# A change to a kernel

A Trainium2 kernel in raw Bass. Each change is traced through the code before it is run; then its result is given, and at the end why.

## The inputs

From the reference program:

~~~python
D_MODEL = 1024
BATCH = 1
SEQ = 256
DEPTH = 2
N_MIXERS = 2
N_SELF_HEADS = 12
N_MEM_HEADS = 4
HEAD_DIM = 64
SELF_WIDTH = N_SELF_HEADS * HEAD_DIM
MEM_WIDTH = N_MEM_HEADS * HEAD_DIM
MIX_WIDTH = SELF_WIDTH + MEM_WIDTH
N_MEM = 256
D_FF = -(-8 * D_MODEL // (3 * 256)) * 256
FOX_Q_BLOCK = 128
MOBA_BLOCK = 256
MOBA_TOPK = 3
MOBA_Q_CHUNK = 32
N_FOX_LAYERS = (DEPTH + 1) // 2
N_MOBA_LAYERS = DEPTH // 2
FOX_PROJ = 3 * SELF_WIDTH + N_SELF_HEADS + MEM_WIDTH
MOBA_PROJ = 3 * SELF_WIDTH + MEM_WIDTH
NEG = -1e30
RMS_EPS = 1e-6
DEPTH_2 = 1
CHUNK = 64
Q_BLOCK = 128
EPS = 1e-6
MLA_HEADS = 8
QK_NOPE = 64
QK_ROPE = 32
QK_HEAD = QK_NOPE + QK_ROPE
V_HEAD = 64
Q_LORA = 256
KV_LORA = 128
ROPE_THETA = 10000.0
LRU_WIDTH = 1024
LRU_BLOCKS = 8
LRU_BW = LRU_WIDTH // LRU_BLOCKS
CONV_WIDTH = 4
LRU_C = 8.0
PEER_HEADS = 8
N_KEYS = 128
N_EXPERTS = N_KEYS * N_KEYS
PEER_DKEY = 256
PEER_HALF = PEER_DKEY // 2
PEER_TOPK = 16
TOKEN_BLOCK = 128
_drawn_inputs = setup_inputs
def setup_inputs(seed=0):
    out = dict(first_inputs(seed))
    for name, value in second_inputs(seed + 1).items():
        if name != "x":
            out[name + "_2"] = value
    return out
def setup_inputs(seed=0):
    import zlib
    import numpy as np
    out = dict(_drawn_inputs(seed))
    spreads = {}
    factors = {'norm_mix': 3.374,
     'norm_mem': 8.0,
     'b_ada_2': 2.693,
     'norm1_g_2': 8.0,
     'q_a_norm_g_2': 8.0,
     'kv_a_norm_g_2': 8.0,
     'q_norm_g_2': 8.0,
     'k_norm_g_2': 8.0,
     'conv_b_2': 5.206,
     'b_rg_2': 30.474,
     'b_ig_2': 21.498,
     'norm2_g_2': 44.634}
    for name, (base, spread) in spreads.items():
        noise = np.random.default_rng([zlib.crc32(name.encode()), seed]).standard_normal(out[name].shape)
        drawn = base * np.exp(spread * noise) if base else spread * noise
        out[name] = __import__('jax').numpy.asarray(drawn.astype(out[name].dtype))
    for name, factor in factors.items():
        out[name] = (out[name] * factor).astype(out[name].dtype)
    return out
~~~

## The kernel

This version passes the check below. Parts that the changes do not touch are left out, as marked.

~~~python
from contextlib import ExitStack
import numpy as np
import concourse.bass as bass
from concourse import mybir
P = 128
T = 256
NB = T // P
D = 1024
KC = D // P
FF = 2816
NF = FF // P
HEADS = 12
ITEMS = 32
DH = 64
QKH = 96
# ... lines 16 to 40 left out
FUSED = (("qm", 0, 0), ("qm", 1, 1), ("q", 0, 1), ("k", 0, 1), ("v", 0, 1), ("v", 1, 0),
# ... lines 42 to 49 left out
WARM = 6
# ... lines 51 to 56 left out
    for layer in range(2):
# ... lines 58 to 124 left out
def two_blocks(nc, wstream, x_t, mem_t, cols, const, head_gains, c_rows, positions, w_krope, w_uq, w_ukv,
               w_rg, w_ig, sub_keys, w_ada, expert_u, expert_v, out):
    with ExitStack() as ctx:
# ... lines 128 to 132 left out
        def sem(name):
            return ctx.enter_context(nc.semaphore(name))
        ring = sb("ring", [P, RING * D])
        X = sb("X", [P, KC, T])
        X2L, = beneath("x2_lo", [P, 1, KC, T])
        XN = sb("XN", [P, KC, T])
# ... lines 139 to 161 left out
        XH, XL = beneath("x_split", [P, 2, KC, T])
# ... lines 163 to 167 left out
        ada = sb("ada", [P, 2 * D])
        FH, FL = beneath("product_split", [P, 2, 2, T])
        soft = sb("soft", [P, 12 * T])
# ... lines 171 to 177 stand in the diff
        latw = sb("latw", [P, 2 * MH * QKH + MH * 128])
        splits = early_splits
        con = sb("con", [P, N_CONST])
# ... lines 181 to 192 left out
        RS = sb("RS", [P, T])
# ... lines 194 to 247 left out
        def colv(name, c=0):
            return col[:, COLS[name] + c:COLS[name] + c + 1]
        PS = ctx.enter_context(nc.psum_tensor("PS", [P, 8, 512], F32))
# ... lines 251 to 256 left out
        xh_ready, xl_ready = sem("xh_ready"), sem("xl_ready")
# ... lines 258 to 265 left out
        x_updated = sem("x_updated")
        tile_for = {"act": sem("tile_for_act"), "vec": sem("tile_for_vec"), "res": sem("tile_for_residual"),
                    "std": sem("sum_for_std")}
        took = {"act": sem("act_took"), "vec": sem("vec_took"), "res": x_updated, "std": sem("std_ready")}
        residual_squared, summed = sem("residual_squared"), sem("summed")
        squared, normed, mem_normed = sem("squared"), sem("normed"), sem("mem_normed")
# ... lines 272 to 278 left out
            sem("sums_set"), sem("pair_sums"), sem("root"), sem("mean_ready"), sem("diag_set"), sem("spread"), sem("rs_copied"))
        rope_hi, rope_lo = sem("rope_hi"), sem("rope_lo")
# ... lines 281 to 286 stand in the diff
        lora_normed = sem("lora_normed")
        hsq_ready, hstd_ready, qk_normed = sem("hsq_ready"), sem("hstd_ready"), sem("qk_normed")
# ... lines 289 to 303 left out
        def counts():
            awaited, made = {}, {}
            def due(s, k=1):
                awaited[s.name] = awaited.get(s.name, 0) + k
                return awaited[s.name]
            def one(s, k=1):
                made[s.name] = made.get(s.name, 0) + k
                return 1
            def own(s):
                return made[s.name]
# ... lines 314 to 326 left out
        group_base = [0, 16, 32]
        MEM_GROUPS = 4
# ... lines 329 to 334 stand in the diff
            return HL[:, pair, :] if layer < 2 else MEMH[:, 4 + pair, :]
        def keys_of(pair, b):
# ... lines 337 to 345 left out
        def _(sp):
            order = stream_order()
            def unit_rows(a, i=None):
                if i is None:
# ... lines 350 to 395 left out
        def _(gp):
# ... lines 397 to 420 left out
            def v_row(i):
                n, k = i // EXPK, i % EXPK
                if i == 4 or i == 6:
                    gp.wait_ge(took["act"], QUERIES_FROM + 3 * i // 2)
# ... lines 425 to 435 left out
        def _(pe):
            due, one, own = counts()
            free = {}
            made = {"act": 0, "vec": 0, "res": 0, "std": 0}
            unit = [0]
            def begin(bank):
                if bank in free:
                    pe.wait_ge(*free[bank])
# ... lines 444 to 453 left out
            def tile_T(bank, by, src, waits=None):
                begin(bank)
                w = next_unit()
                for k in range(KC):
                    if waits is not None:
                        pe.wait_ge(waits, due(waits))
# ... lines 460 to 462 left out
                mm.then_inc(tile_for[by], handed(bank, by))
            def split_T(out, u, i, xh, xl, hi_waits=None, lo_waits=None):
                pe.wait_ge(hi_ready, u + 1 if i is None else i * RING + (u + 1))
                for k in range(KC):
                    if hi_waits is not None:
# ... lines 468 to 471 left out
                pe.wait_ge(units_begun, u + 1 if i is None else i * RING + (u + 1))
                for k in range(KC):
                    pe.matmul(out, lo_of(u)[:, k * P:(k + 1) * P], xh[:, k, :], start=False, stop=False)
                for k in range(KC):
                    if lo_waits is not None:
# ... lines 477 to 479 left out
            def proj(bank, u, x, waits=(None, None)):
                begin(bank)
                mm = split_T(PS[:, bank, 0:T], u, None, x[0], x[1], *waits)
# ... lines 483 to 508 left out
            def chunk_sum(bank):
                pe.wait_ge(summed, due(summed, KC - 1))
                begin(bank)
                pe.matmul(PS[:, bank, 0:T], ones[:, 0:P], SQ[:, 0, :], start=True, stop=True).then_inc(
                    tile_for["std"], handed(bank, "std"))
            def keep_busy(times, bank=6):
                for _ in range(times):
                    pe.matmul(PS[:, bank, 0:T], ident, ones, start=True, stop=True)
            def transpose_tile(bank, by, parts):
# ... lines 518 to 520 left out
                mm.then_inc(tile_for[by], handed(bank, by))
            def group_scores(layer, g):
                pair, b = groups[layer][g]
                nk, base = keys_of(pair, b), group_base[layer]
                if g % 2 == 0:
                    pe.wait_ge(took["act"], pair_taken[layer, pair])
# ... lines 527 to 588 left out
            def first_block(layer):
# ... lines 590 to 602 left out
                fresh = (xh_ready, xl_ready)
                if layer == 0:
                    proj(bank["gate", 0], at + 4, x, fresh)
                    fresh = (None, None)
                before, earlier = None, None
                if layer == 0:
                    pe.wait_ge(const_loaded, 16)
                for s, (kind, c, _) in enumerate(FUSED[:-KC]):
# ... lines 611 to 613 left out
                    else:
                        proj(bank[kind, c], u, x, fresh)
                        fresh = (None, None)
# ... lines 617 to 624 left out
                    if layer == 0 and (kind, c) == ("v", 0):
                        pe.wait_ge(fcum_ready, due(fcum_ready))
                        begin(FQ_BANK)
# ... lines 628 to 630 left out
                    attend(layer, group_at[s], before, earlier)
                    before, earlier = group_at[s], before
                out_at = FUSED_AT[layer] + len(FUSED) - KC
                for c in range(HELD):
                    u, s = out_at + c, len(FUSED) - KC + c
                    begin(bank["wo", c])
# ... lines 637 to 639 left out
                    attend(layer, group_at[s], before, earlier)
                    before, earlier = group_at[s], before
                pe.wait_ge(heads_lo, base + 14)
                for c in range(HELD):
                    if c == HELD - 1:
                        group_values(layer, earlier)
# ... lines 646 to 649 left out
                    mm.then_inc(tile_for["res"], handed(bank["wo", c], "res"))
                for c in range(HELD, KC):
                    u = out_at + c
# ... lines 653 to 672 stand in the diff
                    pe.wait_ge(hi_ready, u + 1 if i is None else i * RING + (u + 1))
                    pe.wait_ge(units_begun, u + 1 if i is None else i * RING + (u + 1))
                    for o in range(KC):
                        out_o = PS[:, 4 + o // 2, (o % 2) * T:(o % 2 + 1) * T]
                        whi, wlo = (w[:, o * P:(o + 1) * P] for w in (hi_of(u), lo_of(u)))
                        mm = pe.matmul(out_o, whi, FH[:, par, :], start=first and o % 2 == 0, stop=False,
# ... lines 679 to 681 left out
                        pe.matmul(out_o, wlo, FH[:, par, :], start=False, stop=False, skip_group_check=True)
                        mm = pe.matmul(out_o, whi, FL[:, par, :], start=False, stop=last, skip_group_check=True)
                        if last and o % 2 and o < KC - 1:
                            mm.then_inc(down_part, 1)
                    mm.then_inc(down_done, 1)
# ... lines 687 to 692 stand in the diff
                    for m in range(2):
                        gate_up(i * 2 + (m + 2), m, u + 3 * m, i, True)
                        down(i * 2 + (m + 1), 1 - m, u + 3 * m + 2, i)
# ... lines 696 to 698 left out
                for bank in range(4):
                    free[bank] = (ff_ready, base + NF)
                made["res"] += KC
# ... lines 702 to 709 left out
            norm_sum(3, XN, KC, units=start_units)
# ... lines 711 to 715 left out
            begin(3)
# ... lines 717 to 723 left out
            keep_busy(2)
            for a in range(2):
                pe.wait_ge(diag_set, a + 1)
                begin(2 - a)
                pe.matmul(PS[:, 2 - a, 0:T], ones[:, 0:P], DG[:, 0:T] if a == 0 else DG[:, T:2 * T],
                          start=True, stop=True).then_inc(spread, 1)
            free[3] = (diag_set, 2)
            free[2] = (normed, 5 * KC)
            free[1] = (rs_copied, 1)
            keep_busy(2)
            x2 = (X2H, X2L)
            proj(bank["lat", 0], LAT_AT, x2, (xh_ready, xl_ready))
            for c in range(1, 3):
                proj(bank["lat", c], LAT_AT + c, x2)
            begin(bank["kr", 0])
# ... lines 739 to 757 left out
            for b in range(NB):
                for g in range(2):
                    at = bank["uq", 2 * b + g]
                    begin(at)
# ... lines 762 to 781 left out
            before, earlier = None, None
            for c in range(16):
# ... lines 784 to 793 left out
                before, earlier = now, before
            pe.wait_ge(heads_lo, group_base[2] + len(groups[2]))
            for j in range(4):
                u = WA_AT + j
                for o in range(2):
                    at = bank["wa", 2 * j + o]
                    begin(at)
# ... lines 801 to 803 left out
                    for q, (w, low) in enumerate(((hi_of(u), 0), (lo_of(u), 0), (hi_of(u), 4))):
# ... lines 805 to 810 left out
            for c in range(KC):
                at, u = bank["wl", c], WL_AT + c
                begin(at)
                mm = split_T(PS[:, at, 0:T], u, None, RECH, RECL, *((rech_ready, recl_ready) if c == 0 else (None, None)))
                mm.then_inc(tile_for["vec"], handed(at, "vec"))
            for c in range(KC):
                at, u = bank["wo", c], WO2_AT + c
                begin(at)
                mm = split_T(PS[:, at, 0:T], u, None, YH, YL, *((yh_ready, yl_ready) if c == 0 else (None, None)))
                mm.then_inc(tile_for["res"], handed(at, "res"))
            unit[0] = SPLIT_UNITS
            keep_busy(3, 7)
            chunk_sum(6)
            keep_busy(WARM, 7)
            due(normed, 5 * KC)
            def key_scores(h, bank):
                begin(bank)
                for b in range(NB):
                    for q in range(2):
                        j = 2 * h + q
# ... lines 831 to 833 left out
            def query(j):
                at = 2 + j % 2
                begin(at)
# ... lines 837 to 843 left out
                for k in range(KC):
                    if j == 0:
                        pe.wait_ge(normed, due(normed))
                    mm = pe.matmul(PS[:, at, 0:T], w[:, k * P:(k + 1) * P], XN[:, k, :], start=(k == 0), stop=(k == KC - 1))
                mm.then_inc(tile_for["act"], handed(at, "act"))
            def scores_of(h):
                if h == 0:
                    pe.wait_ge(keys_loaded, 16)
                pe.wait_ge(took["act"], made["act"])
# ... lines 853 to 901 left out
        def _(act):
# ... lines 903 to 905 left out
            act.dma_start(X[:], x_t).then_inc(x_loaded, 16)
# ... lines 907 to 914 left out
            def std(bank, width, dst=RS):
                act.wait_ge(tile_for["std"], due(tile_for["std"]))
                act.activation(dst[:], PS[:, bank, 0:T], ACT.Sqrt, bias=EPS, scale=1.0 / width).then_inc(took["std"], 1)
            def split_hi(u, i=None):
# ... lines 919 to 921 left out
                act.wait_ge(unit_landed[u % RING], v if i is None else i * 16 + v)
                if u >= SPLITS:
                    act.wait_ge(split_begun, u - 1 if i is None else i * RING + (u - 1))
                act.activation(hi_of(u), raw(u), ACT.Copy).then_inc(hi_ready, 1)
            def chunks_hi(dst, src, s, done, chunks=range(KC)):
                for c in chunks:
                    act.wait_ge(s, due(s))
                    act.activation(dst[:, c, :], src[:, c, :], ACT.Copy).then_inc(done, 1)
            def take(dst, src, func=ACT.Copy, **kw):
                act.wait_ge(tile_for["act"], due(tile_for["act"]))
                act.activation(dst, src, func, **kw).then_inc(took["act"], one(took["act"]))
            def group_exps(layer, g):
                pair, b = groups[layer][g]
                nk, base = keys_of(pair, b), group_base[layer]
                act.wait_ge(rowmax, base + g + 1)
                if g >= 2:
                    act.wait_ge(pt_ready, base + g - 1)
                src, dst = score_banks(nk) if pair >= 6 else two(SC, g, nk), two(PR, g, nk)
                for hh in range(2):
                    a = 2 * (g % 2) + hh
                    e = act.activation(dst[:, hh, :], src[:, hh, :], ACT.Exp, bias=nmax[:, a:a + 1],
                                       accum_out=ssum[:, a:a + 1])
                e.then_inc(exp_done, 1)
            def group_turned(layer, g):
                pair, b = groups[layer][g]
                nk, base = keys_of(pair, b), group_base[layer]
                act.wait_ge(pt_ready, base + g + 1)
                if g >= 2:
                    act.wait_ge(pv_done, base + g - 1)
                act.activation(two(PT, g, nk), halves(6, nk), ACT.Copy).then_inc(pt_copied, 1)
            def group_heads(layer, g):
                pair, b = groups[layer][g]
                act.wait_ge(pv_done, group_base[layer] + g + 1)
                act.activation(HH[:, pair, b * P:(b + 1) * P], PS[:, 7, 0:P], ACT.Copy).then_inc(heads_ready, 1)
            def forget_gate():
                act.wait_ge(took["act"], own(took["act"]))
                act.activation(FG[:], FY[:], ACT.Abs).then_inc(act_step, one(act_step))
                act.wait_ge(act_step, own(act_step))
                act.activation(FG[:], FG[:], ACT.Exp, scale=-1.0).then_inc(act_step, one(act_step))
                act.wait_ge(lam_ready, 1)
                act.activation(spl[:, 1, :], spl[:, 0, :], ACT.Exp, scale=-1.0).then_inc(act_step, one(act_step))
# ... lines 963 to 965 left out
            def first_block(layer):
# ... lines 967 to 977 left out
                if layer == 0:
                    chunks_hi(XH, XN, normed, xh_ready)
                take(KT[:, 7, :], tile("km", 1))
                split_hi(at + 4)
                if layer:
                    chunks_hi(XH, XN, normed, xh_ready)
                take(V[:, :, 768:D], value_tile("vm", 1))
                split_hi(at + 5)
                if layer == 0:
                    split_hi(at + 6)
# ... lines 988 to 1000 stand in the diff
                        take(QT[:, c, :], tile("q", c), scale=DH ** -0.5)
                    elif kind == "qm":
                        take(QT[:, 6 + c, :], tile("qm", c), scale=DH ** -0.5)
# ... lines 1004 to 1007 left out
                    before, earlier, earliest = group_at[s], before, earlier
                out_at = FUSED_AT[layer] + len(FUSED) - KC
                for c in range(HELD):
                    if before is not None:
                        group_exps(layer, before)
                    group_turned(layer, earlier)
                    if earliest is not None:
# ... lines 1015 to 1017 left out
                    before, earlier, earliest = group_at[len(FUSED) - KC + c], before, earlier
                group_heads(layer, earliest)
                group_turned(layer, earlier)
                group_heads(layer, earlier)
                split_hi(out_at + HELD)
                early_table(ACT.Sqrt)
                for c in range(KC):
# ... lines 1025 to 1040 stand in the diff
                        act.wait_ge(down_done, f + (base - 1))
                    act.activation(FH[:, par, :], FA[:, par, :], ACT.Copy).then_inc(fh_ready, 1)
                u = LAYER_AT[layer] + PROJ_UNITS[layer]
                if layer == 0:
                    act.wait_ge(setup_loaded, 16 * 4)
                    act.activation(cs, cs, ACT.Silu).then_inc(c_ready, 1)
                else:
                    act.activation(WKRH, wkr[:, :, :], ACT.Copy).then_inc(rope_hi, 1)
                    early_table(ACT.Silu)
# ... lines 1050 to 1098 left out
            act.activation(roots[:, 0, :], PS[:, 3, 0:2 * NB].rearrange("p (b j) -> p b j", b=NB)[:, :, 0], ACT.Sqrt,
                           bias=EPS, scale=1.0 / D).then_inc(root, 1)
            act.wait_ge(mean_ready, 1)
            act.activation(roots[:, 3, :], roots[:, 2, :], ACT.Sqrt, bias=EPS, scale=1.0 / D).then_inc(root, 1)
            for c in range(KC):
                act.wait_ge(normed, due(normed))
                act.activation(X2H[:, c, :], XN[:, c, :], ACT.Identity, bias=mod[:, c:c + 1]).then_inc(xh_ready, 1)
            split_hi(LAT_AT + 2)
            act.wait_ge(spread, 2)
            act.activation(RS[:], PS[:, 1, 0:T], ACT.Copy).then_inc(rs_copied, 1)
# ... lines 1109 to 1113 left out
            act.wait_ge(took["act"], own(took["act"]))
            squares(HT, chunks=3)
            for c in range(KC):
# ... lines 1117 to 1120 left out
                act.activation(LX[:, c, 3:3 + T], PS[:, bank["lx", c], 0:T], ACT.Copy).then_inc(took["act"], one(took["act"]))
# ... lines 1122 to 1132 left out
            for b in range(NB):
                for g in range(2):
# ... lines 1135 to 1138 left out
                    act.activation(V[:, b, g * T:(g + 1) * T].rearrange("p (h e) -> p h e", h=4),
                                            src[:, :, NOPE:P], ACT.Copy).then_inc(took["act"], one(took["act"]))
            act.wait_ge(took["act"], own(took["act"]))
            act.activation(soft[:, 0:768], QKN[:, 0, :], ACT.Square).then_inc(qk_squared, 1)
            for c in range(KC):
# ... lines 1144 to 1149 left out
                if c == 5:
                    for q in range(4):
                        act.wait_ge(hsq_ready, due(hsq_ready))
                        act.activation(hs8[:, q, 8:16], hs8[:, q, 0:8], ACT.Sqrt, bias=EPS,
                                       scale=1.0 / QKH).then_inc(hstd_ready, 1)
            for c in range(KC):
                act.wait_ge(tile_for["act"], due(tile_for["act"]))
                act.activation(SQ[:, c, :], PS[:, bank["lru", c], 0:T], ACT.Sigmoid, bias=colv("b_rg", c))
                act.activation(MEM[:, c, :], PS[:, bank["lru", c], T:2 * T], ACT.Sigmoid,
                               bias=colv("b_ig", c)).then_inc(took["act"], one(took["act"]))
            act.wait_ge(took["act"], own(took["act"]))
            act.wait_ge(sp_ready, due(sp_ready))
            def decays(chunks):
                for c in chunks:
                    act.activation(TH[:, c, :], SQ[:, c, :], ACT.Tanh, scale=spl[:, 2, c:c + 1])
                    act.activation(SQ[:, c, :], SQ[:, c, :], ACT.Exp,
# ... lines 1166 to 1180 stand in the diff
                        take((QT if c < 2 else KT)[0:QKH, 4 * g:4 * g + 4, (c % 2) * P:(c % 2 + 1) * P],
                             PS[0:QKH, bank["qk", 2 * c + g], 0:512].rearrange("p (h e) -> p h e", h=4))
                if c == 5:
                    act.wait_ge(one_m_ready, 4)
                    act.activation(TH[:, :, :], TH[:, :, :], ACT.Sqrt).then_inc(root_ready, 1)
                if c >= 9:
                    act.wait_ge(rec_ready, due(rec_ready))
                    act.activation(RECH[:, c - 9, :], XC[:, c - 9, :], ACT.Copy).then_inc(rech_ready, 1)
                now = c - GROUP_FROM if GROUP_FROM <= c < GROUP_FROM + len(groups[2]) else None
                before, earlier, earliest = now, before, earlier
            act.wait_ge(rec_ready, due(rec_ready))
            act.activation(RECH[:, KC - 1, :], XC[:, KC - 1, :], ACT.Copy).then_inc(rech_ready, 1)
            for j in range(4):
                split_hi(WA_AT + j + 2)
            for c in range(KC):
                split_hi(WL_AT + c + 2)
                act.wait_ge(y_ready, due(y_ready))
                act.activation(YH[:, c, :], Y[:, c, :], ACT.Copy).then_inc(yh_ready, 1)
            early_table(ACT.Sqrt)
            for c in range(KC):
                split_hi(WO2_AT + c + 2)
                act.wait_ge(x_updated, due(x_updated))
                act.activation(SQ[:, c, :], X[:, c, :], ACT.Square).then_inc(residual_squared, 1)
            std(6, D)
            for c in range(KC):
                act.wait_ge(scaled, c + 1)
                act.activation(XN[:, c, :], XN[:, c, :], ACT.Identity, bias=mod[:, 24 + c:25 + c]).then_inc(normed, 1)
# ... lines 1208 to 1211 left out
            def exp_best(n):
                par = n % 2
                act.wait_ge(best_ready, n + 1)
                act.activation(gexp[:, par, 0:EXPK], best2[:, par, :], ACT.Exp, bias=gexp[:, par, 17:18],
                               accum_out=gexp[:, par, 16:17]).then_inc(gexp_ready, 1)
            def weight(i):
# ... lines 1218 to 1224 left out
                act.activation(wts[:, s:s + 1], gel[:, s:s + 1], ACT.Copy, scale=prob[:, n % 2, k:k + 1]).then_inc(w_ready, 1)
# ... lines 1226 to 1228 left out
                act.activation(DIAG[:, i % 8, :], ident, ACT.Copy, scale=wts[:, s:s + 1]).then_inc(diag_ready, 1)
# ... lines 1230 to 1251 left out
        def _(ve):
            due, one, own = counts()
            slopes = [2.0 ** (-8.0 * (h + 1) / HEADS) for h in range(HEADS)]
            def invert_rms(dst=RS):
                ve.wait_ge(took["std"], due(took["std"]))
                ve.reciprocal(dst[:], dst[:]).then_inc(vec_step, one(vec_step))
                ve.wait_ge(vec_step, own(vec_step))
# ... lines 1259 to 1264 left out
            def scale_norm(dst, src, gain, rs, done, chunks=range(KC)):
                for c in chunks:
                    ve.scalar_tensor_tensor(dst[:, c, :], src[:, c, :], gain[:, c:c + 1], rs[:],
                                                     ALU.mult, ALU.mult).then_inc(done, one(done))
            def split_lo(u, i=None):
                if u >= SPLIT_UNITS:
                    return
                ve.wait_ge(hi_ready, u + 1 if i is None else i * RING + (u + 1))
                ve.tensor_tensor(lo_of(u), raw(u), hi_of(u).bitcast(F32), ALU.subtract).then_inc(units_begun, 1)
            def chunks_lo(dst, src, hi, ready, done, chunks=range(KC)):
                for c in chunks:
                    ve.wait_ge(ready, due(ready))
                    ve.tensor_tensor(dst[:, c, :], src[:, c, :], hi[:, c, :].bitcast(F32),
                                     ALU.subtract).then_inc(done, one(done))
            def gain(name):
                return col[:, COLS[name]:COLS[name] + 8]
# ... lines 1281 to 1315 left out
            def group_low(layer, g):
                pair, b = groups[layer][g]
                ve.wait_ge(heads_ready, group_base[layer] + g + 1)
                ve.tensor_tensor(low_heads(layer, pair)[:, b * P:(b + 1) * P], PS[:, 7, 0:P],
                                 HH[:, pair, b * P:(b + 1) * P].bitcast(F32), ALU.subtract).then_inc(heads_lo, 1)
            def first_block(layer):
# ... lines 1322 to 1332 left out
                before, earlier, earliest = None, None, None
                for s, (kind, c, _) in enumerate(FUSED[:-KC]):
# ... lines 1335 to 1341 left out
                    if layer == 0 and s == 1:
                        ve.wait_ge(const_loaded, 16)
                        ve.wait_ge(fgate_logs, due(fgate_logs))
                        ve.scalar_tensor_tensor(FY[:], FY[:], 0.0, FG[:], ALU.min, ALU.subtract).then_inc(vec_step, one(vec_step))
# ... lines 1346 to 1354 left out
                    if layer == 0 and (kind, c) == ("v", 1):
                        ve.wait_ge(tile_for["vec"], due(tile_for["vec"]))
                        ve.tensor_copy(FQ[:], PS[:, FQ_BANK, 0:T]).then_inc(took["vec"], one(took["vec"]))
                        ve.wait_ge(took["vec"], own(took["vec"]))
                    if before is not None:
                        group_tops(layer, before)
                    if s:
                        split_lo(FUSED_AT[layer] + s + 1)
                    if before is not None:
                        group_normalise(layer, before)
                    if earliest is not None:
                        group_low(layer, earliest)
                    before, earlier, earliest = group_at[s], before, earlier
                out_at = FUSED_AT[layer] + len(FUSED) - KC
                for c in range(HELD):
                    if before is not None:
                        group_tops(layer, before)
                    if c < HELD - 1:
                        split_lo(out_at + c + 1)
                    if before is not None:
                        group_normalise(layer, before)
                    if earliest is not None:
                        group_low(layer, earliest)
                    before, earlier, earliest = group_at[len(FUSED) - KC + c], before, earlier
                group_low(layer, earliest)
                group_low(layer, earlier)
                split_lo(out_at + HELD)
# ... lines 1382 to 1395 stand in the diff
                ve.tensor_tensor_reduce(w, w, cs, 1.0, 0.0, ALU.mult, ALU.add,
                                        adat[:, s:s + 1]).then_inc(vec_step, 1)
                ve.wait_ge(vec_step, step)
# ... lines 1399 to 1412 stand in the diff
                        ve.wait_ge(down_done, f + (base - 1))
                    ve.tensor_tensor(FL[:, par, :], FA[:, par, :], FH[:, par, :].bitcast(F32),
# ... lines 1415 to 1426 stand in the diff
                split_lo(u + 4)
                if layer == 0:
                    scale_norm(MN, MEM, gain("norm_mem1"), RM, mem_normed, range(0, 4))
                else:
                    trig(0, 0)
                    ve.wait_ge(rope_hi, 1)
# ... lines 1433 to 1438 stand in the diff
                split_lo(u + 6)
                if layer == 0:
                    scale_norm(MN, MEM, gain("norm_mem1"), RM, mem_normed, range(4, KC))
# ... lines 1442 to 1461 left out
                        for m in range(2):
                            looped(u, i, m)
# ... lines 1464 to 1469 stand in the diff
                    split_lo(u + 2)
                    if layer == 0:
                        half = KC // 2 * (f % 2)
                        chunks_lo(MEML, MN, MEMH, mh_ready, ml_ready, range(half, half + KC // 2))
# ... lines 1474 to 1477 left out
                for c in range(KC):
# ... lines 1479 to 1482 left out
                    ve.tensor_tensor(X[:, c, :], X[:, c, :], PS[:, 4 + c // 2, (c % 2) * T:(c % 2 + 1) * T],
                                              ALU.add).then_inc(x_updated, one(x_updated))
                ve.wait_ge(x_updated, own(x_updated))
# ... lines 1486 to 1520 left out
            def conv(chunks):
                for c in chunks:
                    ve.wait_ge(took["act"], LX_TAKEN + c + 1)
# ... lines 1524 to 1535 left out
            def head_scale(s):
# ... lines 1537 to 1559 left out
                ve.tensor_tensor(t1, w[0], w[1], ALU.subtract).then_inc(vec_step, one(vec_step))
# ... lines 1561 to 1581 left out
            ve.scalar_tensor_tensor(gs1[:], mod[:, 8:16], 1.0, gain("norm1"), ALU.add, ALU.mult).then_inc(vec_step, one(vec_step))
            ve.scalar_tensor_tensor(gs2[:], mod[:, 32:40], 1.0, gain("norm2"), ALU.add, ALU.mult).then_inc(vec_step, one(vec_step))
            ve.tensor_scalar(mod[:, 16:24], mod[:, 16:24], 0.5, None, ALU.mult).then_inc(vec_step, one(vec_step))
            ve.wait_ge(vec_step, own(vec_step) - 2)
            ve.tensor_tensor(gsf[:], gs1[:], gain("norm_final"), ALU.mult).then_inc(vec_step, one(vec_step))
# ... lines 1587 to 1603 left out
            for c in range(KC):
                ve.scalar_tensor_tensor(XN[:, c, :], X[:, c, :], gsf[:, c:c + 1], PS[:, 2, 0:T],
                                        ALU.mult, ALU.mult).then_inc(normed, one(normed))
            split_lo(LAT_AT + 2)
            for c in range(KC):
                ve.wait_ge(xh_ready, due(xh_ready))
                ve.scalar_tensor_tensor(X2L[:, c, :], XN[:, c, :], mod[:, c:c + 1], X2H[:, c, :].bitcast(F32),
                                        ALU.add, ALU.subtract).then_inc(xl_ready, one(xl_ready))
# ... lines 1612 to 1635 left out
            for c in range(KC):
                split_lo(GATE2_AT + c + 2)
                if c == 0:
                    ve.wait_ge(took["act"], LATENT_TAKEN)
# ... lines 1640 to 1656 left out
            def recurrence_lo(chunks):
                for q in chunks:
                    ve.wait_ge(rech_ready, due(rech_ready))
                    ve.tensor_tensor(RECL[:, q, :], XC[:, q, :], RECH[:, q, :].bitcast(F32), ALU.subtract).then_inc(recl_ready, 1)
            before, earlier, earliest = None, None, None
            for c in range(16):
# ... lines 1663 to 1672 left out
                if c == 1:
                    ve.wait_ge(took["act"], RGIG_TAKEN)
# ... lines 1675 to 1695 left out
                before, earlier, earliest = now, before, earlier
            split_lo(WA_AT + 1)
            for j in range(4):
# ... lines 1699 to 1701 left out
                for q in range(2 * j, 2 * j + 2):
                    ve.wait_ge(tile_for["vec"], due(tile_for["vec"]))
                    ve.scalar_tensor_tensor(Y[:, q, :], MG[q], 1.0, PS[:, bank["wa", q], 0:T],
                                            ALU.add, ALU.mult).then_inc(took["vec"], one(took["vec"]))
            for c in range(KC):
                ve.wait_ge(tile_for["vec"], due(tile_for["vec"]))
                ve.scalar_tensor_tensor(SC[:, c % 2, :], MG[8 + c], 1.0, PS[:, bank["wl", c], 0:T],
                                        ALU.add, ALU.mult).then_inc(took["vec"], one(took["vec"]))
                ve.wait_ge(took["vec"], own(took["vec"]))
                ve.tensor_tensor(Y[:, c, :], Y[:, c, :], SC[:, c % 2, :], ALU.add).then_inc(y_ready, one(y_ready))
                split_lo(WL_AT + c + 2)
                ve.wait_ge(yh_ready, due(yh_ready))
                ve.tensor_tensor(YL[:, c, :], Y[:, c, :], YH[:, c, :].bitcast(F32), ALU.subtract).then_inc(yl_ready, 1)
            for c in range(KC):
                split_lo(WO2_AT + c + 2)
                ve.wait_ge(tile_for["res"], due(tile_for["res"]))
                ve.scalar_tensor_tensor(X[:, c, :], PS[:, bank["wo", c], 0:T], mod[:, 16 + c:17 + c], X[:, c, :],
                                                 ALU.mult, ALU.add).then_inc(x_updated, one(x_updated))
# ... lines 1720 to 1723 left out
            for c in range(KC):
                ve.scalar_tensor_tensor(XN[:, c, :], X[:, c, :], gs2[:, c:c + 1], RS[:], ALU.mult, ALU.mult).then_inc(scaled, 1)
            def top_part(n, q):
                par = n % 2
# ... lines 1728 to 1768 left out
                elif q == 9:
                    ve.wait_ge(topk_step, own(topk_step))
                    ve.max_index(pos[:, 8:16], best[:, 8:16], CAND2).then_inc(topk_step, one(topk_step))
                    ve.tensor_scalar(gexp[:, par, 17:18], best[:, 0:1], -1.0, None, ALU.mult).then_inc(best_ready, 1)
# ... lines 1773 to 1801 left out
            def probabilities(n):
                par = n % 2
                ve.wait_ge(gexp_ready, n + 1)
                ve.reciprocal(gexp[:, par, 18:19], gexp[:, par, 16:17]).then_inc(topk_step, one(topk_step))
# ... lines 1806 to 1823 left out
            for n in range(2):
                ve.wait_ge(took["act"], QUERIES_FROM + 3 * (n + 1))
                for q in range(EXPK):
                    top_part(n, q)
            for n in range(GROUPS):
# ... lines 1829 to 1832 left out
                for k in range(EXPK):
                    row_dot(n * EXPK + k)
                    if n < 6 and k == 0:
                        ve.wait_ge(took["act"], QUERIES_FROM + 3 * (n + 3))
# ... lines 1837 to 1843 left out
                    if n == 9 and k == 8:
                        ve.wait_ge(took["act"], FINAL_TAKEN)
# ... lines 1846 to 1867 left out
    for layer in range(2):
# ... lines 1869 to 1949 left out
~~~

## The check

Each version is built for the chip and then run in the instruction-level simulator with its race detector on. The run must end, and the outputs must be finite and agree with the reference within bounds. A version can fail by a data race, a semaphore race, a deadlock, NaN or inf, wrong values, a read of memory that it has not written, or a refusal by the build. The simulator fills memory that was never written with NaN and refuses most reads of bytes that still belong to an earlier tile. The race detector takes semaphore waits and drains, with what follows from them, as order. Queue order serves between TensorE's matmuls and transposes, except in the row-tile case below; on another engine it does not order a compute instruction's write after an earlier compute instruction's read, whatever the distance. It also counts as data races, when nothing orders them, two engines on one PSUM bank and 32-partition quadrant, reads included; two matmuls from different row tiles of one tiling mode into one bank and quadrant; and two Pool instructions in which different Q7 cores both read or both write the same 16 partitions, the cores being counted from each operand's start partition. A wait on an engine's compute instruction covers its earlier compute instructions. Most reads of SBUF or PSUM bytes last written under another tensor's name are refused, padding included.

## Change 1, to the kernel above

~~~diff
--- before.py
+++ after.py
@@ -171,7 +171,9 @@
         SC = soft[:, 4 * T:8 * T].rearrange("p (s t) -> p s t", s=4)
         PR = soft[:, 8 * T:12 * T].rearrange("p (s t) -> p s t", s=4)
         PT = soft[:, 0:4 * T].rearrange("p (s t) -> p s t", s=4)
-        SG = SC
+        SG = SC[:, 0:2, :]
+        GS = SC[:, 2:4, :]
+        US = PR[:, 2:4, :]
         start_units = soft[:, 0:P]
         FA = PR
         late_split, = beneath("late_split", [P, 1, 2 * D])
@@ -281,6 +283,7 @@
         rech_ready, recl_ready, yh_ready, yl_ready = sem("rech_ready"), sem("recl_ready"), sem("yh_ready"), sem("yl_ready")
         keys_loaded, scaled = sem("keys_loaded"), sem("scaled")
         krope_set, qk_squared = sem("krope_set"), sem("qk_squared")
+        gate_scaled, up_scaled = sem("gate_scaled"), sem("up_scaled")
         gate_ready, up_ready, silu_done, ff_ready, down_done = (
             sem("gate_ready"), sem("up_ready"), sem("silu_done"), sem("ff_ready"), sem("down_done"))
         c_ready, angle_ready, trig_ready = sem("c_ready"), sem("angle_ready"), sem("trig_ready")
@@ -329,6 +332,8 @@
         mask_base = [-MEM_GROUPS, 12 - MEM_GROUPS, 24]
         group_at = group_steps()
         banks = [tile_banks(0), tile_banks(1), second_banks()]
+        def ff_bank(layer, which, par):
+            return (1 - layer + 2 * which + par) % 4
         def masks_by(layer, g):
             return mask_base[layer] + g + 1
         def low_heads(layer, pair):
@@ -653,20 +658,20 @@
                     begin(bank["wo", c])
                     mm = out_part(bank["wo", c], u, PAIR_ORDER, first=True, last=True, signal=True)
                     mm.then_inc(tile_for["res"], handed(bank["wo", c], "res"))
-                keep_busy(3)
-                chunk_sum(7)
-                keep_busy(WARM)
             def feed_forward(layer):
                 base = NF * layer
-                for by in made:
-                    pe.wait_ge(took[by], made[by])
                 def gate_up(f, par, u, i, waits, fresh=False):
-                    for which, (s, done, bank) in enumerate(((silu_done, gate_ready, par), (ff_ready, up_ready, 2 + par))):
+                    for which, (s, done) in enumerate(((gate_scaled, gate_ready), (up_scaled, up_ready))):
+                        bank = ff_bank(layer, which, par)
                         if waits:
                             pe.wait_ge(s, f + (base - 1))
+                        else:
+                            begin(bank)
                         ready = (xh_ready, xl_ready) if fresh and which == 0 else (None, None)
                         mm = split_T(PS[:, bank, 0:T], u + which, i, XH, XL, *ready)
                         mm.then_inc(done, 1)
+                        if fresh and which == 0:
+                            chunk_sum(7)
                 def down(f, par, u, i, first=False, last=False):
                     pe.wait_ge(fh_ready, f + (base + 1))
                     pe.wait_ge(fl_ready, f + (base + 1))
@@ -687,6 +692,8 @@
                 u = LAYER_AT[layer] + PROJ_UNITS[layer]
                 gate_up(0, 0, u, None, False, fresh=True)
                 gate_up(1, 1, u + 2, None, False)
+                for by in made:
+                    pe.wait_ge(took[by], made[by])
                 down(0, 0, u + 4, None, first=True)
                 u += 5
                 with pe.Fori(0, (NF - 2) // 2) as i:
@@ -988,13 +995,13 @@
                     take(FY[:], tile("gate", 0), ACT.Identity, bias=colv("b_f"))
                 before, earlier, earliest = None, None, None
                 for s, (kind, c, _) in enumerate(FUSED[:-KC]):
+                    if before is not None:
+                        group_exps(layer, before)
+                    if earlier is not None:
+                        group_turned(layer, earlier)
                     if earliest is not None:
                         group_heads(layer, earliest)
-                    if earlier is not None:
-                        group_turned(layer, earlier)
                     split_hi(FUSED_AT[layer] + s + 2)
-                    if before is not None:
-                        group_exps(layer, before)
                     if layer == 0 and s == 0:
                         forget_gate()
                     if kind == "q":
@@ -1025,16 +1032,16 @@
                     if 0 < c < KC - 1:
                         split_hi(out_at + HELD + c)
                     act.wait_ge(x_updated, due(x_updated))
+                    act.activation(XH[:, c, :], X[:, c, :], ACT.Copy, scale=colv(f"norm_ffn{layer}", c)).then_inc(xh_ready, 1)
                     act.activation(SQ[:, c, :], X[:, c, :], ACT.Square).then_inc(residual_squared, 1)
                 std(7, D)
-                chunks_hi(XH, XN, normed, xh_ready)
             def feed_forward(layer):
                 base = NF * layer
                 def silu(f, par, waits):
-                    act.wait_ge(gate_ready, f + (base + 1))
+                    act.wait_ge(gate_scaled, f + (base + 1))
                     if waits:
                         act.wait_ge(ff_ready, f + (base - 1))
-                    act.activation(SG[:, par, :], PS[:, par, 0:T], ACT.Silu).then_inc(silu_done, 1)
+                    act.activation(SG[:, par, :], GS[:, par, :], ACT.Silu).then_inc(silu_done, 1)
                 def product_hi(f, par, waits):
                     act.wait_ge(ff_ready, f + (base + 1))
                     if waits:
@@ -1166,15 +1173,15 @@
                                    scale=spl[:, 3, c:c + 1]).then_inc(decay_ready, one(decay_ready))
             before, earlier, earliest = None, None, None
             for c in range(16):
+                if before is not None:
+                    group_exps(2, before)
+                if earlier is not None:
+                    group_turned(2, earlier)
                 if earliest is not None:
                     group_heads(2, earliest)
-                if earlier is not None:
-                    group_turned(2, earlier)
                 if c < 4:
                     decays((2 * c, 2 * c + 1))
                 split_hi(MERGE_AT + c + 2)
-                if before is not None:
-                    group_exps(2, before)
                 take(MG[c], PS[:, bank["merge", c], 0:T], ACT.Tanh, scale=0.5)
                 if c < 4:
                     for g in range(2):
@@ -1382,14 +1389,15 @@
                 for c in range(KC):
                     ve.wait_ge(tile_for["res"], due(tile_for["res"]))
                     ve.tensor_tensor(X[:, c, :], X[:, c, :], PS[:, bank["wo", c], 0:T], ALU.add).then_inc(x_updated, one(x_updated))
+                    ve.wait_ge(xh_ready, due(xh_ready))
+                    ve.wait_ge(x_updated, own(x_updated))
+                    ve.scalar_tensor_tensor(XL[:, c, :], X[:, c, :], colv(f"norm_ffn{layer}", c), XH[:, c, :].bitcast(F32),
+                                            ALU.mult, ALU.subtract).then_inc(xl_ready, one(xl_ready))
                     if 0 < c < KC - 1:
                         split_lo(out_at + HELD + c)
                     if c:
                         add_square(c - 1)
                 add_square(KC - 1)
-                invert_rms()
-                scale_norm(XN, X, gain(f"norm_ffn{layer}"), RS, normed)
-                chunks_lo(XL, XN, XH, xh_ready, xl_ready)
             def ada_sum(landings, step, j, s):
                 w = ada[:, s * D:(s + 1) * D]
                 ve.wait_ge(ada_landed[s], landings)
@@ -1399,14 +1407,22 @@
                 ve.tensor_copy(mod[:, bass.ds(j, 1)], adat[:, s:s + 1]).then_inc(ada_used, 1)
             def feed_forward(layer):
                 base = NF * layer
+                def scale_gate(f, par, waits):
+                    ve.wait_ge(gate_ready, f + (base + 1))
+                    if waits:
+                        ve.wait_ge(silu_done, f + (base - 1))
+                    ve.tensor_tensor(GS[:, par, :], PS[:, ff_bank(layer, 0, par), 0:T], RS[:], ALU.mult).then_inc(gate_scaled, 1)
                 def product(f, par, waits):
+                    ve.wait_ge(up_ready, f + (base + 1))
+                    if waits:
+                        ve.wait_ge(ff_ready, f + (base - 1))
+                    ve.tensor_tensor(US[:, par, :], PS[:, ff_bank(layer, 1, par), 0:T], RS[:], ALU.mult).then_inc(up_scaled, 1)
+                    ve.wait_ge(up_scaled, f + (base + 1))
                     ve.wait_ge(silu_done, f + (base + 1))
-                    ve.wait_ge(up_ready, f + (base + 1))
                     if waits:
                         ve.wait_ge(fh_ready, f + (base - 1))
                         ve.wait_ge(fl_ready, f + (base - 1))
-                    ve.tensor_tensor(FA[:, par, :], SG[:, par, :], PS[:, 2 + par, 0:T],
-                                     ALU.mult).then_inc(ff_ready, 1)
+                    ve.tensor_tensor(FA[:, par, :], SG[:, par, :], US[:, par, :], ALU.mult).then_inc(ff_ready, 1)
                 def product_lo(f, par, waits):
                     ve.wait_ge(fh_ready, f + (base + 1))
                     if waits:
@@ -1415,12 +1431,15 @@
                                      ALU.subtract).then_inc(fl_ready, 1)
                 def looped(u, i, m):
                     split_lo(u + 3 * m, i)
+                    scale_gate(i * 2 + (m + 2), m, True)
                     split_lo(u + 3 * m + 1, i)
                     product(i * 2 + (m + 2), m, True)
                     product_lo(i * 2 + (m + 2), m, True)
                     split_lo(u + 3 * m + 2, i)
                 u = LAYER_AT[layer] + PROJ_UNITS[layer]
                 split_lo(u + 2)
+                invert_rms()
+                scale_gate(0, 0, False)
                 split_lo(u + 3)
                 product(0, 0, False)
                 product_lo(0, 0, False)
@@ -1433,6 +1452,7 @@
                     ve.tensor_tensor(WKRL, wkr[:, :, :], WKRH.bitcast(F32), ALU.subtract).then_inc(rope_lo, 1)
                     ve.memset(two_sums[:, :, 0], 1.0)
                     ve.tensor_tensor(two_sums[:, :, 1], gain("norm_final"), gain("norm_final"), ALU.mult).then_inc(sums_set, 1)
+                scale_gate(1, 1, False)
                 split_lo(u + 5)
                 product(1, 1, False)
                 product_lo(1, 1, False)
@@ -1464,6 +1484,7 @@
                 u += 3 * (NF - 4)
                 for f in (NF - 2, NF - 1):
                     split_lo(u)
+                    scale_gate(f, f % 2, True)
                     split_lo(u + 1)
                     product(f, f % 2, True)
                     product_lo(f, f % 2, True)
~~~

### Trace

1. Hunks in diff order.
   - `soft` views: SG = SC[0:2], GS = SC[2:4], US = PR[2:4]; FA = PR, used at slots 0 and 1.
   - New semaphores `gate_scaled`, `up_scaled`.
   - `ff_bank(layer, which, par)` picks PSUM banks 0 to 3.
   - TensorE: `keep_busy` calls and `chunk_sum(7)` leave `first_block`. `chunk_sum(7)` follows the first gate tile, and the `took` waits move to before `down(0, ...)`.
   - ScalarE: exps, turned and heads are reordered (layers 0 and 1, and block 2). XH is written per chunk with `scale=colv(...)`. `chunks_hi(XH, XN, normed, xh_ready)` is removed, and silu reads GS.
   - VectorE: XL is written per chunk. `scale_norm(XN, X, gain(...), RS, normed)` and `chunks_lo` are removed, `invert_rms` moves into `feed_forward`, and `scale_gate` and the US product are added.

2. Buffers. SC holds 4T columns, so SG takes soft 4T..6T and GS 6T..8T. PR starts at 8T, so FA slots 0 and 1 take 8T..10T and US 10T..12T. They are disjoint. GS is written before silu reads it, since silu waits `gate_scaled, f + (base + 1)`. For f = 2, base = 0, `scale_gate` waits `silu_done` ≥ 1, so silu(0) has finished with slot 0. US at f = 2 waits `ff_ready` ≥ 1, the product that read US at f = 0. Both uses are closed by waits.

3. Operands. XH is a Copy with a [P,1] scale, a form the kernel also uses for `DIAG`. XL is a `scalar_tensor_tensor` over X, a column and XH. GS and US each read one PSUM input and RS from SBUF, which respects the one-PSUM-input limit that the Trainium skill's PSUM page gives. The product now reads only SBUF.

4. PSUM banks. Layer 0: gate uses banks 1, 2 and up uses 3, 0. Layer 1: gate 0, 1 and up 2, 3. Every set of four is distinct, and VectorE reads with the same function. First use goes through `begin(bank)`; gate f = 2 waits `gate_scaled` ≥ 1, the read at f = 0. Bank 7 is written by `chunk_sum`, read by `std`, and later overwritten by `down` at o = 6, 7. The loop `pe.wait_ge(took[by], made[by])` covers "std" and stands before `down(0, ...)`, so that bank is ordered.

5. Can the new per-chunk wait cycle? VectorE at chunk c increments `x_updated`, then waits `xh_ready` for c. ScalarE at chunk c first runs `split_hi(out_at + HELD + c)`, which waits `split_begun` at one less than that unit number. The setter of `split_begun` is left out. Read as progress of TensorE, it concerns units up to out_at+HELD+c-2, whose low parts VectorE issued by its chunk c-2. At c = 6 the needed unit is no later than the last `wo` tile if HELD is 3. Nothing there needs the current XL. The printed lines show no cycle.

6. XH and XL overwrite the operands of the fused projections. `x_updated` follows `tile_for["res"]`, which a later matmul raises after the projections; matmuls complete in program order, so those reads are over. RS stays live through the feed-forward. After layer 0's feed-forward the next `std` into RS follows `norm_sum`, which waits `squared` from ScalarE instructions that wait `x_updated` from VectorE instructions after the last scaling, so that overwrite is ordered too.

7. Start of the feed-forward. TensorE gate(0) waits eight `xh_ready` and eight `xl_ready`, then `chunk_sum(7)` waits seven `summed`. VectorE ran `add_square(KC - 1)` before `feed_forward`, so those arrive. `std` raises `took["std"]`, and `invert_rms` precedes `scale_gate(0, 0, False)`. This part can run. The ScalarE reorder depends partly on the body of `attend`, which is left out; its printed waits refer only to groups already issued.

8. Removed blocks and their counts. The removed `scale_norm(..., normed)` incremented `normed` KC = 8 times per layer, and the removed `chunks_hi` waited for those increments with `due(normed)`. ScalarE's own counts therefore shrink consistently. Do other engines count `normed` by constants? They do: `free[2] = (normed, 5 * KC)` and `due(normed, 5 * KC)` on TensorE.

9. Run the old count: mixer norm of layer 0, 8; feed-forward norm 0, 16; mixer norm of layer 1, 24; feed-forward norm 1, 32; the block 2 `ve.scalar_tensor_tensor(XN[:, c, :], ... gsf ...)`, 40. That matches 5 * KC = 40. The mixer increments themselves are left out, but `chunks_hi(XH, XN, normed, xh_ready)` for each layer waits for them, and 40 leaves exactly 8 each. Memory norms use `mem_normed`.

10. Run the new count: 8 after the mixer of layer 0, 16 after that of layer 1, 24 after block 2's first norm. The diff changes neither `5 * KC` line. At the first `begin(2)` after `free[2]` is set, TensorE waits `normed` ≥ 40 while the value is 24. The next increments are ScalarE's XN with `bias=mod[:, 24 + c:25 + c]`, after `scaled`, which needs the second block's residual and so TensorE's own later matmuls. They would give only 32.

11. Could TensorE avoid bank 2 until then? The bank table is left out, but `query(j)` uses `at = 2 + j % 2`, and at j = 0 it executes `pe.wait_ge(normed, due(normed))` with 5 * KC + 1 = 41 as the first value. The last printed increment brings the semaphore to 32. So the wait cannot be met even if bank 2 is otherwise idle.

12. Weighing. The feed-forward rewrite closes in its printed waits. The certain fault is the stale `normed` threshold: 24, or at most 32, against 40 and 41. TensorE should stop in block 2, and ScalarE and VectorE would then wait for its tiles. No race or wrong value is shown before that. The forecast is a hang.

Verdict before the run: it deadlocks (chance of passing: 4 in 100).

### Result

The version deadlocked.

~~~text
DeadlockException: Deadlock detected!
simulate(): machine quiescent with 23 timeline(s) still parked — deadlock:
  core 0 I-13621: parked on SemWait { wait: SyncWait { sync_type: semaphore, id: 107, ant_name: Some("hi_ready"), wait_mode: sem_ge_imm, wait_value: Some(202), wait_reg: None }, receive_overhead_ns: 7 }
  core 0 I-338: parked on SemWait { wait: SyncWait { sync_type: semaphore, id: 106, ant_name: Some("units_begun"), wait_mode: sem_ge_imm, wait_value: Some(202), wait_reg: None }, receive_overhead_ns: 0 }
  core 0 I-499: parked on SemWait { wait: SyncWait { sync_type: semaphore, id: 108, ant_name: Some("split_begun"), wait_mode: sem_ge_imm, wait_value: Some(232), wait_reg: None }, receive_overhead_ns: 8 }
[cut]
~~~

## Trying a fix

Steps 8 to 11 found this fault. The printed `hi_ready` 202, `units_begun` 202 and `split_begun` 232 are likely downstream waits behind stopped TensorE; the cut message omits its `normed` wait. Both TensorE constants must become `3 * KC`, covering the bank wait and `query` numbering.

~~~diff
--- before.py
+++ after.py
@@ -736,5 +736,5 @@
                           start=True, stop=True).then_inc(spread, 1)
             free[3] = (diag_set, 2)
-            free[2] = (normed, 5 * KC)
+            free[2] = (normed, 3 * KC)
             free[1] = (rs_copied, 1)
             keep_busy(2)
@@ -830,5 +830,5 @@
             chunk_sum(6)
             keep_busy(WARM, 7)
-            due(normed, 5 * KC)
+            due(normed, 3 * KC)
             def key_scores(h, bank):
                 begin(bank)
~~~

Bank 2 now waits for 24, the last `gsf` chunk that reads it, and `query(0)` waits for 25 to 32, matching ScalarE's eight final increments. No space or instruction is added. The remaining risks are a stale `normed` constant in a left-out line, and a race or ordering fault in block 2, whose reordered attention has not yet been shown to run. Both feed-forwards likely ran already, which favours a pass. Chance of passing: 85 in 100.

The patched version passed the check.

The run confirms that both totals at `3 * KC` let the program end with values in bounds and no race found; it was not run on a chip. The patch cures the fault, adds no order and gives up no part of the change. Neither hunk was tested alone. The try's link from the three printed waits to TensorE guessed at left-out lines, as did its remark that both feed-forwards had run. No other printed line needs mending.

## Why change 1 failed

The rule comes from the code: a wait for a value that the program never produces cannot end. Before the change both constants matched the increments made before the final norm, feed-forward norms included. The Trainium skill's page on debugging hangs names unsatisfiable semaphore waits as a cause, so a chip would hang too (not run).

The trace in hindsight. The forecast was right, and steps 8 to 11 decided it; the patched version's pass agrees with their count. Step 5 guessed `HELD` as 3 and the setter of `split_begun`. Step 7's account of the ScalarE reorder rested on the left-out `attend` body, step 6's of the next `std` into `RS` partly on left-out lines, and step 9's mixer counts were inferred. The patched version keeps the per-chunk XH and XL, the reordered exps and the bank rotation, so the simulator accepts them; nothing about the chip follows. The trace named no second fault, and the run showed none.

To carry over. When a change removes or adds increments of a semaphore, recount every later wait on it whose threshold rests on a constant, on whichever engine, such as `free[2] = (normed, 5 * KC)` and the waits that start from `due(normed, 5 * KC)`.
